# A change to a kernel

A Trainium2 kernel in Tile. Each change is traced through the code before it is run; then its result is given, and at the end why.

## The inputs

From the reference program:

~~~python
D_MODEL = 1024
BATCH = 1
SEQ = 256
DEPTH = 2
D_MIX = 2 * D_MODEL
D_SSD = D_MIX // 2
SSD_HEAD_DIM = 64
SSD_HEADS = D_SSD // SSD_HEAD_DIM
SSD_GROUPS = 2
SSD_HEADS_PER_GROUP = SSD_HEADS // SSD_GROUPS
SSD_STATE = 128
SSD_CHUNK = 128
CONV_WIDTH = 4
D_CONV = D_SSD + 2 * SSD_GROUPS * SSD_STATE
D_SGU = D_MIX - D_SSD
SGU_HEAD_DIM = 128
SGU_HEADS = D_SGU // SGU_HEAD_DIM
SGU_CHUNK = 128
D_IN_PROJ = D_SSD + D_CONV + SSD_HEADS + 2 * D_SGU
D_FF = 3584
N_EXPERTS = 8
TOP_K = 2
N_DENSE = (DEPTH + 1) // 2
N_MOE = DEPTH // 2
EPS = 1e-6
kernel_name = 'hymba_style_ssd_gmlp_moe_trunk'
_drawn_inputs = setup_inputs
def setup_inputs(seed: int = 0) -> dict:
    key = jax.random.key(seed)
    ks = jax.random.split(key, 24)
    f32 = jnp.float32
    def nrm(k, shape, scale):
        return jax.random.normal(k, shape, f32) * scale
    def gain(k, shape):
        return 1.0 + 0.02 * jax.random.normal(k, shape, f32)
    dt0 = jnp.exp(jax.random.uniform(ks[5], (DEPTH, SSD_HEADS), f32, np.log(1e-3), np.log(1e-1)))
    dt_bias = dt0 + jnp.log(-jnp.expm1(-dt0))
    a_log = jnp.log(jax.random.uniform(ks[6], (DEPTH, SSD_HEADS), f32, 1.0, 16.0))
    return {
        'x': jax.random.normal(ks[0], (BATCH, SEQ, D_MODEL), f32),
        'norm_mix_g': gain(ks[1], (DEPTH, D_MODEL)),
        'w_in': nrm(ks[2], (DEPTH, D_MODEL, D_IN_PROJ), D_MODEL ** -0.5),
        'conv_w': nrm(ks[3], (DEPTH, CONV_WIDTH, D_CONV), CONV_WIDTH ** -0.5),
        'conv_b': nrm(ks[4], (DEPTH, D_CONV), 0.02),
        'dt_bias': dt_bias,
        'a_log': a_log,
        'd_skip': gain(ks[7], (DEPTH, SSD_HEADS)),
        'ssd_norm_g': gain(ks[8], (DEPTH, D_SSD)),
        'sgu_norm_g': gain(ks[9], (DEPTH, D_SGU)),
        'sgu_norm_b': nrm(ks[10], (DEPTH, D_SGU), 0.02),
        'w_spatial': nrm(ks[11], (DEPTH, SGU_HEADS, SGU_CHUNK, SGU_CHUNK), SGU_CHUNK ** -0.5),
        'b_spatial': gain(ks[12], (DEPTH, SGU_HEADS, SGU_CHUNK)),
        'sgu_out_g': gain(ks[13], (DEPTH, D_SGU)),
        'w_out': nrm(ks[14], (DEPTH, D_MIX, D_MODEL), D_MIX ** -0.5),
        'norm_ffn_g': gain(ks[15], (DEPTH, D_MODEL)),
        'ffn_w_gate': nrm(ks[16], (N_DENSE, D_MODEL, D_FF), D_MODEL ** -0.5),
        'ffn_w_up': nrm(ks[17], (N_DENSE, D_MODEL, D_FF), D_MODEL ** -0.5),
        'ffn_w_down': nrm(ks[18], (N_DENSE, D_FF, D_MODEL), D_FF ** -0.5),
        'moe_w_router': nrm(ks[19], (N_MOE, D_MODEL, N_EXPERTS), D_MODEL ** -0.5),
        'moe_w_gate': nrm(ks[20], (N_MOE, N_EXPERTS, D_MODEL, D_FF), D_MODEL ** -0.5),
        'moe_w_up': nrm(ks[21], (N_MOE, N_EXPERTS, D_MODEL, D_FF), D_MODEL ** -0.5),
        'moe_w_down': nrm(ks[22], (N_MOE, N_EXPERTS, D_FF, D_MODEL), D_FF ** -0.5),
        'final_norm_g': gain(ks[23], (D_MODEL,)),
    }
def setup_inputs(seed=0):
    import zlib
    import numpy as np
    out = dict(_drawn_inputs(seed))
    spreads = {}
    factors = {'d_skip': 2.914, 'sgu_norm_g': 4.143, 'sgu_norm_b': 2.927, 'final_norm_g': 2.905}
    for name, (base, spread) in spreads.items():
        noise = np.random.default_rng([zlib.crc32(name.encode()), seed]).standard_normal(out[name].shape)
        drawn = base * np.exp(spread * noise) if base else spread * noise
        out[name] = __import__('jax').numpy.asarray(drawn.astype(out[name].dtype))
    for name, factor in factors.items():
        out[name] = (out[name] * factor).astype(out[name].dtype)
    return out
~~~

## The kernel

This version passes the check below.

~~~python
from contextlib import ExitStack, nullcontext
import concourse.bass as bass
import concourse.tile as tile
from concourse import mybir
from concourse._compat import with_exitstack
F32 = mybir.dt.float32
F32R = mybir.dt.float32r
BF16 = mybir.dt.bfloat16
I32 = mybir.dt.int32
AF = mybir.ActivationFunctionType
ALU = mybir.AluOpType
AX = mybir.AxisListType
PSUM = bass.MemoryType.PSUM
P = 128
T = 256
DM = 1024
DFF = 3584
NE = 8
DEPTH = 2
EPS = 1e-6
RW = 96
SILU = 3
MUL = 1
EV = 3
WARM = 48
PRIO = 400
URGENT = 1500
C_XS = 1024
C_BC = 2048
C_DT = 2560
C_U = 2576
C_V = 3600
class Trunk:
    def __init__(self, ctx, tc, a, out, taps=None):
        self.ctx, self.tc, self.nc, self.a, self.out = ctx, tc, tc.nc, a, out
        self.taps = taps or {}
        ctx_pool = lambda **k: ctx.enter_context(tc.tile_pool(**k))
        self.cp = ctx_pool(name="const", bufs=1)
        self.rp = ctx_pool(name="raw", bufs=1)
        self.wp = ctx_pool(name="split", bufs=1)
        self.ps = ctx_pool(name="psum", bufs=4, space=PSUM)
        self.slots, self.order, self.splits = [], [], []
        self.add_slots(self.rp, "raw", 2)
        self.n = 0
    def name(self, s):
        self.n += 1
        return f"{s}{self.n}"
    def tap(self, key, t):
        if key in self.taps:
            self.nc.gpsimd.dma_start(self.taps[key], t)
    def bank(self, tag="ps"):
        return self.ps.tile([P, 512], F32, tag=tag, name=self.name(tag))
    def constants(self, tp):
        nc, cp = self.nc, self.cp
        d = tp.tile([P, P], I32, name="diff")
        nc.gpsimd.iota(d, pattern=[[1, P]], base=0, channel_multiplier=-1)
        self.ident = cp.tile([P, P], F32, name="ident")
        nc.vector.tensor_scalar(self.ident, d, 0.0, None, op0=ALU.is_equal)
        self.le = cp.tile([P, P], F32, name="le")
        nc.vector.tensor_scalar(self.le, d, 0.0, None, op0=ALU.is_ge)
        self.lt = tp.tile([P, P], F32, name="lt")
        nc.vector.tensor_scalar(self.lt, d, 0.0, None, op0=ALU.is_gt)
        self.gt_r = cp.tile([P, P], F32R, name="gt")
        nc.vector.tensor_scalar(self.gt_r, d, 0.0, None, op0=ALU.is_lt)
        self.ones_r = cp.tile([P, P], F32R, name="ones")
        nc.vector.tensor_scalar(self.ones_r, d, -float(2 * P), None, op0=ALU.is_gt)
        self.gt, self.ones = self.gt_r.bitcast(F32), self.ones_r.bitcast(F32)
        s = tp.tile([P, P], I32, name="sloti")
        nc.gpsimd.iota(s, pattern=[[1, P]], base=1, channel_multiplier=0)
        self.slot = cp.tile([P, P], F32, name="slot")
        nc.vector.tensor_copy(self.slot, s)
        self.pair = cp.tile([48, 16], F32, name="pair")
        nc.vector.tensor_add(self.pair, self.ident[0:48, 0:16], self.ident[0:48, 32:48])
        self.lt_b = cp.tile([P, P], BF16, name="lt_b")
        nc.vector.tensor_copy(self.lt_b, self.lt)
        self.ones_b = cp.tile([P, P], BF16, name="ones_b")
        nc.vector.memset(self.ones_b, 1.0)
        self.eps = cp.tile([P, 1], F32, name="eps")
        nc.vector.memset(self.eps, EPS)
        self.warm(AF.Sqrt, self.eps)
        self.keep_warm(WARM)
    def params(self, tp):
        nc, cp, a = self.nc, self.cp, self.a
        rows = tp.tile([P, 2, P], F32, tag="cb", bufs=2, name="prow")
        nc.vector.memset(rows, 0.0)
        self.col = {}
        r = 0
        for key, k in (("ssd_norm_g", 8), ("sgu_out_g", 8), ("conv_b", 12), ("norm_ffn_g", 8)):
            n = 2 * k
            nc.sync.dma_start(rows[r:r + n, 0, :], a[key].rearrange("l (k p) -> (l k) p", p=P))
            self.col[key] = (0, r, k)
            r += n
        nc.sync.dma_start(rows[0:96, 1, :], a["conv_w"].rearrange("l w (k p) -> (l w k) p", p=P))
        sm = tp.tile([P, 3, 32], F32, tag="cb", bufs=2, name="smallbc")
        for i, key in enumerate(("dt_bias", "a_log", "d_skip")):
            nc.sync.dma_start(sm[:, i, :], a[key].rearrange("l h -> (l h)").partition_broadcast(P))
        return rows, sm
    def columns(self, rows, sm):
        nc, cp = self.nc, self.cp
        self.pcol = cp.tile([P, 2, P], F32, name="pcol")
        b = self.bank("acc")
        for i in range(2):
            nc.tensor.transpose(b[:, i * P:(i + 1) * P], rows[:, i, :], self.ident)
        nc.vector.tensor_copy(self.pcol, b[:, :2 * P].rearrange("p (a b) -> p a b", a=2))
        self.dtb = cp.tile([P, 32], F32, name="dtb")
        nc.vector.tensor_copy(self.dtb, sm[:, 0, :])
        self.ea = cp.tile([P, 32], F32, name="ea")
        nc.scalar.activation(self.ea, sm[:, 1, :], AF.Exp)
        self.dcol = cp.tile([P, 16], F32, name="dcol")
        dv = sm[:, 2, :].rearrange("p (x two) -> p x two", two=2)
        nc.vector.tensor_copy(self.dcol[0:64, :], dv[0:64, :, 0])
        nc.vector.tensor_copy(self.dcol[64:128, :], dv[64:128, :, 1])
    def pc(self, key, l, k):
        _, r, n = self.col[key]
        c = r + l * n + k
        return self.pcol[:, 0, c:c + 1]
    def cw(self, l, w, k):
        c = (l * 4 + w) * 12 + k
        return self.pcol[:, 1, c:c + 1]
    def bcast(self, pool, src, tag="bc", bufs=2, queue=None):
        t = pool.tile([P, DM], F32, tag=tag, bufs=bufs, name=self.name(tag))
        (queue or self.nc.gpsimd).dma_start(t, src.partition_broadcast(P))
        return t
    def next_gain(self, src, queue=None):
        self.gain = self.bcast(self.cp, src, "gain", 1, queue)
    def add_slots(self, pool, tag, n):
        self.slots += [(pool, f"{tag}{i}") for i in range(n)]
    def drop_slots(self, pool):
        self.slots = [s for s in self.slots if s[0] is not pool]
    def wload(self, view, k, c, pieces=1):
        slot = self.slots.pop(0)
        self.slots.append(slot)
        pool, tag = slot
        t = pool.tile([P, 4096], F32, tag=tag, name=self.name("raw"))
        t = t.rearrange("p (k c) -> p k c", k=k)
        for i in range(pieces):
            ks = slice(i * k // pieces, (i + 1) * k // pieces)
            self.nc.sync.dma_start(t[:, ks, :], view[:, ks, :])
        return t
    def load_cols(self, w, c0, pieces=1):
        return self.wload(w[:, c0:c0 + 512].rearrange("(k p) c -> p k c", p=P), 8, 512, pieces)
    def load_rows(self, w, r0, pieces=1):
        return self.wload(w[r0:r0 + 512, :].rearrange("(k p) c -> p k c", p=P), 4, 1024, pieces)
    def split(self, src, shape):
        nc = self.nc
        hi = self.wp.tile([P] + shape, F32R, tag="whi", bufs=4, name=self.name("whi"))
        lo = self.wp.tile([P] + shape, F32R, tag="wlo", bufs=4, name=self.name("wlo"))
        first, second = self.order.pop(0)() if self.order else (None, None)
        with self.tc.high_priority(offset=self.ahead):
            with self.behind(first):
                a = nc.scalar.copy(hi, src)
            with self.behind(second):
                b = nc.vector.tensor_sub(lo, src, hi.bitcast(F32))
        self.splits = self.splits[-3:] + [(a, b)]
        return hi, lo
    def behind(self, ins):
        return nullcontext() if ins is None else self.tc.issue_after(ins.ins)
    def subs_cols(self, raw):
        for j in range(4):
            hi, lo = self.split(raw[:, 2 * j:2 * j + 2, :], [2, 512])
            for kk in range(2):
                yield 2 * j + kk, hi[:, kk, :], lo[:, kk, :]
    def subs_rows(self, raw):
        for k in range(4):
            hi, lo = self.split(raw[:, k, :], [1024])
            yield k, hi, lo
    def mm3(self, out, sh, sl, mh, ml, start, stop, skip=False):
        mm = self.nc.tensor.matmul
        mm(out, sh, mh, start=start, stop=False, skip_group_check=skip)
        mm(out, sh, ml, start=False, stop=False, skip_group_check=skip)
        self.last_mm = mm(out, sl, mh, start=False, stop=stop, skip_group_check=skip)
        return self.last_mm
    def proj_T(self, raw, x, tag="ps"):
        xh, xl = x
        b = [self.bank(tag) for _ in range(2)]
        for k, hi, lo in self.subs_cols(raw):
            for f in range(4):
                self.mm3(b[f // 2][:, (f % 2) * T:(f % 2 + 1) * T],
                         hi[:, f * P:(f + 1) * P], lo[:, f * P:(f + 1) * P],
                         xh[:, k, :], xl[:, k, :],
                         start=(k == 0 and f % 2 == 0), stop=(k == 7), skip=True)
        return b
    def proj_tok(self, raw, x, ntok=2, tag="ps", by_token=False, between=None):
        xh, xl = x
        b = [self.bank(tag) for _ in range(ntok)]
        subs = self.subs_cols(raw)
        for group, toks in self.walk(subs, ntok, by_token):
            for t in toks:
                ts = slice(t * P, (t + 1) * P)
                if t == 1 and between is not None:
                    between()
                for k, hi, lo in group:
                    self.mm3(b[t], xh[:, k, ts], xl[:, k, ts], hi, lo, start=(k == 0), stop=(k == 7))
        return b
    @staticmethod
    def walk(subs, ntok, by_token):
        if by_token:
            yield list(subs), range(ntok)
        else:
            for s in subs:
                yield [s], range(ntok)
    def down(self, raw, x, k0, acc, first, last, ntok=2):
        xh, xl = x
        ns = [slice(n * 512, (n + 1) * 512) for n in range(2)]
        outer = [(t, range(2)) for t in range(ntok)] if last and ntok > 1 else None
        subs = self.subs_rows(raw)
        after = None
        for group in ([list(subs)] if outer else ([x] for x in subs)):
            for t, halves in outer or [(t, range(2)) for t in range(ntok)]:
                ts = slice(t * P, (t + 1) * P)
                with self.behind(after if outer else None):
                    for k, hi, lo in group:
                        for n in halves:
                            after = self.mm3(acc[t][n], xh[:, k0 + k, ts], xl[:, k0 + k, ts], hi[:, ns[n]], lo[:, ns[n]],
                                             start=(first and k == 0), stop=(last and k == 3))
    def split_psum(self, hi, lo, b):
        return self.nc.scalar.copy(hi, b), self.nc.vector.tensor_sub(lo, b, hi.bitcast(F32))
    def warm(self, func, after):
        j = self.cp.tile([P, 1], F32, tag="junk", name=self.name("junk"))
        self.nc.scalar.activation(j, after, func, scale=0.0, bias=self.ones[:, 0:1])
    def keep_warm(self, n):
        b = self.bank()
        for _ in range(n):
            self.nc.tensor.matmul(b[:, :P], self.ones_b, self.lt_b, start=True, stop=True)
    def rstd(self, pool, ss, n, name):
        r = pool.tile([P, 1], F32, tag="rstd", bufs=8, name=self.name(name))
        self.sqrt = self.nc.scalar.activation(r, ss, AF.Sqrt, bias=self.eps, scale=1.0 / n)
        self.nc.vector.reciprocal(r, r)
        return r
    def rstd_vec(self, pool, ss, n, name):
        nc = self.nc
        w = ss.shape[-1]
        t = [pool.tile([P, w], F32, tag=f"nw{i}", bufs=2, name=self.name(name)) for i in range(3)]
        x, y, z = t
        nc.vector.tensor_scalar(x, ss, 1.0 / n, EPS, op0=ALU.mult, op1=ALU.add)
        yi = y.bitcast(I32)
        nc.vector.tensor_scalar(yi, x.bitcast(I32), 1, None, op0=ALU.logical_shift_right)
        nc.vector.tensor_scalar(yi, yi, -1.0, float(0x5f3759df), op0=ALU.mult, op1=ALU.add)
        for _ in range(3):
            nc.vector.tensor_mul(z, y, y)
            nc.vector.scalar_tensor_tensor(z, z, -0.5, x, op0=ALU.mult, op1=ALU.mult)
            nc.vector.scalar_tensor_tensor(y, z, 1.5, y, op0=ALU.add, op1=ALU.mult)
        return y
    def rms_scale(self, pool, c, scratch):
        ss = pool.tile([P, 1], F32, tag="ss", bufs=4, name=self.name("ss"))
        self.nc.scalar.activation(scratch, self.h[:, c, :], AF.Square, accum_out=ss)
        return self.rstd(pool, ss, DM, "rn")
    def norm_T(self, pool, g, xh, xl, hn):
        sqrt, scale, (hi, lo) = self._norm_T(pool, g, xh, xl, hn, 0)
        added = []
        def add():
            added.append(self.rest(self.splits[-1][1]))
            return sqrt, lo
        self.order = [lambda: (sqrt, scale), add] + [lambda: (hi, added[0])] * 2
        return lambda: self._norm_T(pool, g, xh, xl, hn, 1, hi)
    def _norm_T(self, pool, g, xh, xl, hn, c, after=None):
        nc = self.nc
        with self.tc.high_priority(offset=URGENT):
            with self.behind(after):
                r = self.rms_scale(pool, c, hn[:, c, :])
            sqrt = self.sqrt
            scale = nc.vector.scalar_tensor_tensor(hn[:, c, :], self.h[:, c, :], r, g, op0=ALU.mult, op1=ALU.mult)
            for q in range(2):
                b = self.bank()
                for k in range(4):
                    kk = 4 * q + k
                    nc.tensor.transpose(b[:, k * P:(k + 1) * P], hn[:, c, kk * P:(kk + 1) * P], self.ident)
                bv = b.rearrange("p (k t) -> p k t", k=4)
                d = slice(4 * q, 4 * q + 4), slice(c * P, (c + 1) * P)
                last = self.split_psum(xh[:, d[0], d[1]], xl[:, d[0], d[1]], bv)
        return sqrt, scale, last
    def conv(self, mp, l, b, f0, dst):
        nc = self.nc
        acc = mp.tile([P, 2, T], F32, tag="cacc", bufs=2, name=self.name("cacc"))
        for i in range(2):
            k = f0 + i
            src = b[:, i * T:(i + 1) * T]
            nc.scalar.activation(acc[:, i, :], src, AF.Identity, scale=self.cw(l, 3, k), bias=self.pc("conv_b", l, k))
            for s in range(1, 4):
                nc.vector.scalar_tensor_tensor(acc[:, i, s:], src[:, :T - s], self.cw(l, 3 - s, k),
                                               acc[:, i, s:], op0=ALU.mult, op1=ALU.add)
        nc.scalar.activation(dst, acc, AF.Silu)
    def router(self, l, i):
        nc = self.nc
        self.wr = self.cp.tile([P, 7 * NE + RW], F32, name="wr")
        nc.vector.memset(self.wr[:, 8 * NE:], 0.0)
        wr = self.wr[:, 0:8 * NE].rearrange("p (k e) -> p k e", k=8)
        nc.gpsimd.dma_start(wr, self.a["moe_w_router"][i].rearrange("(k p) e -> p k e", p=P))
        _, r0, n = self.col["norm_ffn_g"]
        g = self.pcol[:, 0, r0 + l * n:r0 + l * n + n, None]
        nc.vector.tensor_tensor(wr, wr, g.to_broadcast([P, 8, NE]), op=ALU.mult)
    def softplus_dt(self, mp, l, b):
        nc = self.nc
        tl = lambda s: mp.tile([P, 2, 16], F32, tag=s, name=self.name(s))
        hb = lambda t: t[:, None, l * 16:(l + 1) * 16].to_broadcast([P, 2, 16])
        x, ab, u, den, s, s2, q, dt, da = (tl("dt" + str(i)) for i in range(9))
        nc.vector.tensor_add(x, b, hb(self.dtb))
        nc.vector.scalar_tensor_tensor(ab, x, -1.0, x, op0=ALU.mult, op1=ALU.max)
        nc.scalar.activation(u, ab, AF.Exp, scale=-1.0)
        nc.vector.tensor_scalar(den, u, 2.0, None, op0=ALU.add)
        nc.vector.reciprocal(den, den)
        nc.vector.tensor_mul(s, u, den)
        nc.vector.tensor_mul(s2, s, s)
        nc.vector.tensor_scalar(q, s2, 1.0 / 15.0, None, op0=ALU.mult)
        for k in (13, 11, 9, 7, 5, 3):
            nc.vector.scalar_tensor_tensor(q, q, 1.0 / k, s2, op0=ALU.add, op1=ALU.mult)
        nc.vector.scalar_tensor_tensor(q, q, 1.0, s, op0=ALU.add, op1=ALU.mult)
        nc.vector.tensor_scalar(dt, x, 0.0, None, op0=ALU.max)
        nc.vector.scalar_tensor_tensor(dt, q, 2.0, dt, op0=ALU.mult, op1=ALU.add)
        nc.vector.scalar_tensor_tensor(da, dt, -1.0, hb(self.ea), op0=ALU.mult, op1=ALU.mult)
        return dt, da
    def sum_sq(self, mp, y, c, ss_bank, col):
        nc = self.nc
        ys = y[:, :, c * P:(c + 1) * P]
        sq = mp.tile([P, 8, P], F32, tag="sq", bufs=1, name=self.name("sq"))
        nc.scalar.activation(sq, ys, AF.Square)
        red = mp.tile([P, P], F32, tag="red", bufs=2, name=self.name("red"))
        nc.vector.tensor_reduce(red, sq.rearrange("p k t -> p t k"), axis=AX.X, op=ALU.add)
        nc.tensor.matmul(ss_bank[:, col:col + 1], red, self.ones[:, 0:1], start=True, stop=True)
    def split_y(self, y, yh, yl, key, l):
        nc = self.nc
        for k in range(8):
            g = self.pc(key, l, k)
            nc.scalar.activation(yh[:, k, :], y[:, k, :], AF.Identity, scale=g)
            nc.vector.scalar_tensor_tensor(yl[:, k, :], y[:, k, :], g, yh[:, k, :].bitcast(F32),
                                           op0=ALU.mult, op1=ALU.subtract)
    def mixer(self, l, mp, sp):
        nc, a = self.nc, self.a
        w_in, w_out = a["w_in"][l], a["w_out"][l]
        big = lambda s, tag=None, bufs=1, dt=F32: mp.tile([P, 8, T], dt, tag=tag or s, bufs=bufs, name=self.name(s))
        xh, xl = (self.mx.tile([P, 8, T], F32R, tag=s, name=self.name(s)) for s in ("xh", "xl"))
        hn = mp.tile([P, 2, DM], F32, tag="u", name=self.name("hn"))
        raws = [self.load_cols(w_in, C_V, 4)]
        rows = self.params(sp) if l == 0 else None
        raws.append(self.load_cols(w_in, C_V + 512))
        dma = (nc.sync if l == 0 else nc.gpsimd).dma_start
        wd = sp.tile([P, 8, 16], F32, tag="wd", name=self.name("wd"))
        ws = sp.tile([P, 8, P], F32, tag="xde", name=self.name("ws"))
        bsp = sp.tile([P, 8, P], F32, tag="bsp", name=self.name("bsp"))
        vg, vb = (sp.tile([P, DM], F32, tag="bc", bufs=2, name=self.name("bc")) for _ in range(2))
        dma(ws, a["w_spatial"][l].rearrange("h i j -> i h j"))
        dma(wd, w_in[:, C_DT:C_DT + 16].rearrange("(k p) c -> p k c", p=P))
        dma(vg, a["sgu_norm_g"][l].partition_broadcast(P))
        dma(vb, a["sgu_norm_b"][l].partition_broadcast(P))
        dma(bsp, a["b_spatial"][l].partition_broadcast(P))
        if l:
            second = self.norm_T(sp, self.gain, xh, xl, hn)
        else:
            second = None
            for c in range(2):
                _, _, (hi, lo) = self._norm_T(sp, self.gain, xh, xl, hn, c)
                if c == 0:
                    self.order = [lambda after=(hi, lo): after]
        x = (xh, xl)
        v = sp.tile([P, 2, DM], F32, tag="hv", name=self.name("v"))
        def v_half(j):
            self.ahead = PRIO if l or j else 0
            b = self.proj_tok(raws[j], x, by_token=(l > 0 and j == 0), between=None if j else second)
            for t in range(2):
                nc.scalar.activation(v[:, t, 512 * j:512 * j + 512], b[t], AF.Gelu)
        v_half(0)
        self.next_gain(a["norm_ffn_g"][l])
        if rows is not None:
            self.columns(*rows)
        nc.gpsimd.affine_select(ws, ws, pattern=[[0, 8], [-1, P]], compare_op=ALU.is_ge, fill=0.0,
                                base=0, channel_multiplier=1)
        wsT = sp.tile([P, 8, P], F32, tag="wsT", name=self.name("wsT"))
        for q in range(2):
            b = self.bank("acc")
            with self.behind(self.last_mm):
                for i in range(4):
                    nc.tensor.transpose(b[:, i * P:(i + 1) * P], ws[:, 4 * q + i, :], self.ident)
            nc.vector.tensor_copy(wsT[:, 4 * q:4 * q + 4, :], b.rearrange("p (h i) -> p h i", h=4))
        v_half(1)
        mv = sp.tile([P, 2, 2], F32, tag="mv", name=self.name("mv"))
        for t in range(2):
            st = sp.tile([P, 2, 6], F32, tag="bst", bufs=2, name=self.name("bst"))
            for j in range(2):
                nc.vector.bn_stats(st[:, j, :], v[:, t, 512 * j:512 * j + 512])
            nc.vector.bn_aggr(mv[:, t, :], st)
        shift = sp.tile([P, 2], F32, tag="dt0", name=self.name("shift"))
        nc.vector.tensor_scalar(shift, mv[:, :, 0], -1.0, None, op0=ALU.mult)
        for t in range(2):
            nc.scalar.activation(v[:, t, :], v[:, t, :], AF.Identity, bias=shift[:, t:t + 1])
        r = self.rstd_vec(sp, mv[:, :, 1], 1.0, "rv")
        for t in range(2):
            nc.vector.scalar_tensor_tensor(v[:, t, :], v[:, t, :], r[:, t:t + 1], vg, op0=ALU.mult, op1=ALU.mult)
            nc.vector.tensor_add(v[:, t, :], v[:, t, :], vb)
        u = big("u")
        for c in range(2):
            cs = slice(c * P, (c + 1) * P)
            for q in range(2):
                b = self.bank("acc")
                for i in range(4):
                    hd = 4 * q + i
                    nc.tensor.matmul(b[:, i * P:(i + 1) * P], v[:, c, hd * P:(hd + 1) * P], wsT[:, hd, :], start=True, stop=True)
                nc.vector.tensor_add(u[:, 4 * q:4 * q + 4, cs], b.rearrange("p (h i) -> p h i", h=4), bsp[:, 4 * q:4 * q + 4, :])
        bcT = sp.tile([P, 4, T], F32, tag="bcT", name=self.name("bcT"))
        b = self.proj_T(self.load_cols(w_in, C_BC), x)
        for i in range(2):
            self.conv(sp, l, b[i], 8 + 2 * i, bcT[:, 2 * i:2 * i + 2, :])
        if l % 2:
            self.router(l, l // 2)
        xs = big("xs")
        xdt = sp.tile([P, 2, DM], F32, tag="xdt", name=self.name("xdt"))
        for j in range(2):
            b = self.proj_T(self.load_cols(w_in, C_XS + 512 * j), x)
            for i in range(2):
                f0 = 4 * j + 2 * i
                self.conv(sp, l, b[i], f0, xs[:, f0:f0 + 2, :])
        wdt = mp.tile([P, 8, P], F32R, tag="yh", name=self.name("wdt"))
        nc.gpsimd.memset(wdt.bitcast(F32), 0.0)
        self.split_psum(wdt[:, :, 0:16], wdt[:, :, 32:48], wd)
        b = self.bank("acc")
        for k in range(8):
            for n in range(2):
                nc.tensor.matmul(b[:, :T], wdt[:, k, :], x[n][:, k, :], start=(k + n == 0), stop=(k + n == 8))
        dtT = sp.tile([48, T], F32, tag="btok", name=self.name("dtT"))
        nc.vector.tensor_copy(dtT, b[0:48, :T])
        b = self.bank("acc")
        for t in range(2):
            nc.tensor.matmul(b[:, 16 * t:16 * t + 16], dtT[:, t * P:(t + 1) * P], self.pair, start=True, stop=True)
        dt, da = self.softplus_dt(sp, l, b[:, :32].rearrange("p (c h) -> p c h", c=2))
        sc = lambda s: sp.tile([P, 16, P], F32, tag="sc", bufs=2, name=self.name(s))
        dec = []
        dah = sp.tile([P, 2, 16], F32R, tag="dt1", name=self.name("dah"))
        dal = sp.tile([P, 2, 16], F32, tag="dt3", name=self.name("dal"))
        nc.scalar.copy(dah, da)
        nc.vector.tensor_sub(dal, da, dah.bitcast(F32))
        def seg(b, w, e, q):
            for n in range(2):
                m = e[q // 2][:, n, 4 * (q % 2):4 * (q % 2) + 4, :].rearrange("p h t -> p (h t)")
                nc.tensor.matmul(b, w, m, start=(n == 0), stop=(n == 1))
        btok = sp.tile([P, 2 * P], F32, tag="btok", name=self.name("btok"))
        cexp = None
        for c in range(2):
            cs = slice(c * P, (c + 1) * P)
            e = []
            for g in range(2):
                both = mp.tile([P, 2, 8, P], F32R, tag=("yh", "yl")[g], name=self.name("e"))
                nc.vector.tensor_tensor(both[:, 0], self.le[:, None, :].to_broadcast([P, 8, P]),
                                        dah.bitcast(F32)[:, c, 8 * g:8 * g + 8, None].to_broadcast([P, 8, P]), op=ALU.mult)
                for i in range(8):
                    nc.scalar.activation(both[:, 1, i, :], self.le, AF.Copy, scale=dal[:, c, 8 * g + i:8 * g + i + 1])
                e.append(both)
            d = sc("d")
            for q in range(4):
                b = self.bank("acc")
                seg(b, self.gt_r, e, q)
                nc.scalar.activation(d[:, 4 * q:4 * q + 4, :], b.rearrange("p (h t) -> p h t", h=4), AF.Exp)
            cb = sp.tile([P, 2, P], F32, tag="cb", bufs=2, name=self.name("cb"))
            b = self.bank("acc")
            for gr in range(2):
                nc.tensor.matmul(b[:, gr * P:(gr + 1) * P], bcT[:, gr, cs], bcT[:, 2 + gr, cs], start=True, stop=True)
            for gr in range(2):
                nc.vector.tensor_mul(cb[:, gr, :], b[:, gr * P:(gr + 1) * P], self.le)
                nc.vector.tensor_mul(d[:, 8 * gr:8 * gr + 8, :], d[:, 8 * gr:8 * gr + 8, :],
                                     cb[:, gr:gr + 1, :].to_broadcast([P, 8, P]))
            dec.append(d)
            if c == 1:
                cexp = sc("cexp")
                for q in range(4):
                    b = self.bank("acc")
                    seg(b, self.ones_r, e, q)
                    nc.scalar.activation(cexp[:, 4 * q:4 * q + 4, :], b.rearrange("p (h t) -> p h t", h=4), AF.Exp)
                for gr in range(2):
                    nc.vector.tensor_mul(cexp[:, 8 * gr:8 * gr + 8, :], cexp[:, 8 * gr:8 * gr + 8, :],
                                         bcT[:, 2 + gr:3 + gr, cs].to_broadcast([P, 8, P]))
            for q in range(2):
                b = self.bank("acc")
                for i in range(4):
                    nc.tensor.transpose(b[:, i * P:(i + 1) * P], xs[:, 4 * q + i, cs], self.ident)
                nc.vector.tensor_tensor(xdt[:, c, 512 * q:512 * q + 512].rearrange("p (h e) -> p h e", h=8),
                                        b.rearrange("p (h e) -> p h e", h=8),
                                        dt[:, c, 8 * q:8 * q + 8, None].to_broadcast([P, 8, 64]), op=ALU.mult)
            if c == 0:
                b = self.bank("acc")
                nc.tensor.matmul(b[:, :16], self.gt, da[:, 0, :], start=True, stop=True)
                dte = sp.tile([P, 16], F32, tag="dte", name=self.name("dte"))
                nc.scalar.activation(dte, b[:, :16], AF.Exp)
                b = self.bank("acc")
                for gr in range(2):
                    nc.tensor.transpose(b[:, gr * P:(gr + 1) * P], bcT[:, gr, cs], self.ident)
                nc.scalar.copy(btok, b[:, :2 * P])
                xde = sp.tile([P, DM], F32, tag="xde", name=self.name("xde"))
                nc.vector.tensor_tensor(xde.rearrange("p (h e) -> p h e", h=16),
                                        xdt[:, 0, :].rearrange("p (h e) -> p h e", h=16),
                                        dte[:, :, None].to_broadcast([P, 16, 64]), op=ALU.mult)
                prev = sp.tile([P, DM], F32, tag="prev", name=self.name("prev"))
                for gr in range(2):
                    b = self.bank("acc")
                    nc.tensor.matmul(b, btok[:, gr * P:(gr + 1) * P], xde[:, 512 * gr:512 * gr + 512], start=True, stop=True)
                    nc.scalar.copy(prev[:, 512 * gr:512 * gr + 512], b)
            for q in range(2):
                b = self.bank("acc")
                for i in range(4):
                    for j in range(2):
                        hd = 2 * (4 * q + i) + j
                        o = b[64 * j:64 * j + 64, i * P:(i + 1) * P]
                        hs = slice(hd * 64, hd * 64 + 64)
                        nc.tensor.matmul(o, xdt[:, c, hs], d[:, hd, :], start=True, stop=(c == 0))
                        if c == 1:
                            nc.tensor.matmul(o, prev[:, hs], cexp[:, hd, :], start=False, stop=True)
                for i in range(4):
                    f = 4 * q + i
                    nc.vector.scalar_tensor_tensor(xs[:, f, cs], xs[:, f, cs], self.dcol[:, l * 8 + f:l * 8 + f + 1],
                                                   b[:, i * P:(i + 1) * P], op0=ALU.mult, op1=ALU.add)
        return x, xs, u
    def mixer_out(self, l, mp, xpool, x, xs, u):
        nc, a = self.nc, self.a
        w_in, w_out = a["w_in"][l], a["w_out"][l]
        big = lambda s, tag=None, bufs=1, dt=F32: mp.tile([P, 8, T], dt, tag=tag or s, bufs=bufs, name=self.name(s))
        for j in range(2):
            b = self.proj_T(self.load_cols(w_in, C_U + 512 * j), x)
            for i in range(2):
                f0 = 4 * j + 2 * i
                ug = self.mb.tile([P, 2, T], F32, tag="zu", bufs=2, name=self.name("ug"))
                nc.scalar.activation(ug, b[i].rearrange("p (f t) -> p f t", f=2), AF.Gelu)
                nc.vector.tensor_mul(u[:, f0:f0 + 2, :], u[:, f0:f0 + 2, :], ug)
        gh, gl = big("gh", "yh", dt=F32R), big("gl", "yl", dt=F32R)
        self.split_y(u, gh, gl, "sgu_out_g", l)
        for j in range(2):
            b = self.proj_T(self.load_cols(w_in, 512 * j), x)
            for i in range(2):
                f0 = 4 * j + 2 * i
                z = self.mb.tile([P, 2, T], F32, tag="zu", bufs=2, name=self.name("z"))
                nc.scalar.activation(z, b[i].rearrange("p (f t) -> p f t", f=2), AF.Silu)
                nc.vector.tensor_mul(xs[:, f0:f0 + 2, :], xs[:, f0:f0 + 2, :], z)
        self.add_slots(xpool, "rawx", 4)
        self.slots = self.slots[2:] + self.slots[:2]
        acc = [[self.bank("acc") for _ in range(2)] for _ in range(2)]
        for j in range(2):
            self.down(self.load_rows(w_out, DM + 512 * j), (gh, gl), 4 * j, acc, j == 0, j == 1)
        ssb = self.bank()
        for c in range(2):
            self.sum_sq(self.mb, u, c, ssb, c)
        r = self.rstd_vec(self.mb, ssb[:, 0:2], DM, "rg")
        yh, yl = (self.mx.tile([P, 8, T], F32R, tag=s, name=self.name(s)) for s in ("xh", "xl"))
        self.split_y(xs, yh, yl, "ssd_norm_g", l)
        self.add_h(acc, r)(None)
        ssb = self.bank("acc")
        for c in range(2):
            self.sum_sq(self.mb, xs, c, ssb, c)
        r = self.rstd_vec(self.cp, ssb[:, 0:2], DM, "rs")
        acc = [[self.bank() for _ in range(2)] for _ in range(2)]
        self.warm(AF.Sqrt, r[:, 0:1])
        for j in range(2):
            self.down(self.load_rows(w_out, 512 * j), (yh, yl), 4 * j, acc, j == 0, j == 1)
        self.rest = self.add_h(acc, r)
    def add_h(self, acc, r=None):
        self._add_h(acc, r, 0)
        return lambda after: self._add_h(acc, r, 1, after)
    def _add_h(self, acc, r, t, after=None):
        nc = self.nc
        with self.tc.high_priority(offset=URGENT), self.behind(after):
            for n in range(2):
                hs = self.h[:, t, n * 512:(n + 1) * 512]
                if r is None:
                    ins = nc.vector.tensor_add(hs, acc[t][n], hs)
                else:
                    ins = nc.vector.scalar_tensor_tensor(hs, acc[t][n], r[:, t:t + 1], hs, op0=ALU.mult, op1=ALU.add)
        return ins
    def ffn(self, l, i, fp):
        nc, a = self.nc, self.a
        wg, wu, wd = a["ffn_w_gate"][i], a["ffn_w_up"][i], a["ffn_w_down"][i]
        xh = fp.tile([P, 8, T], F32R, name=self.name("fxh"))
        xl = fp.tile([P, 8, T], F32R, name=self.name("fxl"))
        hn = fp.tile([P, 2, DM], F32, name=self.name("fhn"))
        second = self.norm_T(fp, self.gain, xh, xl, hn)
        x = (xh, xl)
        acc = [[self.bank("acc") for _ in range(2)] for _ in range(2)]
        nch = DFF // 512
        pend = None
        def turn(hh, hl, sg):
            for q in range(2):
                b = self.bank()
                for k in range(4):
                    nc.tensor.transpose(b[:, k * P:(k + 1) * P], sg[:, q, k * P:(k + 1) * P], self.ident)
                ts = slice(q * P, (q + 1) * P)
                self.split_psum(hh[:, :, ts], hl[:, :, ts], b.rearrange("p (k t) -> p k t", k=4))
        for c in range(nch + 1):
            cur = None
            if c < nch:
                hh = fp.tile([P, 4, T], F32R, tag="hh", bufs=2, name=self.name("hh"))
                hl = fp.tile([P, 4, T], F32R, tag="hl", bufs=2, name=self.name("hl"))
                sg = fp.tile([P, 2, 512], F32, tag="sg", bufs=2, name=self.name("sg"))
                proj = (lambda raw, between=None: self.proj_tok(raw, x, by_token=True, between=between)) if c == 0 else (
                    lambda raw, between: self.proj_T(raw, x))
                bg = proj(self.load_cols(wg, 512 * c), second)
                if c == 1:
                    turn(*pend, sg0)
                if c == 0:
                    self.next_gain(a["norm_mix_g"][l + 1])
                for q in range(2):
                    nc.scalar.activation(sg[:, q, :], bg[q], AF.Silu)
                bu = proj(self.load_cols(wu, 512 * c), None)
                for q in range(2):
                    nc.vector.tensor_mul(sg[:, q, :], bu[q], sg[:, q, :])
                    if c == 0:
                        sg0 = sg
                    else:
                        s = slice(2 * q, 2 * q + 2)
                        self.split_psum(hh[:, s, :], hl[:, s, :], sg[:, q, :].rearrange("p (f t) -> p f t", f=2))
                if c == nch - 1:
                    self.warm(AF.Sqrt, hh[:, 3, T - 1:T].bitcast(F32))
                cur = (hh, hl)
            if pend is not None:
                self.down(self.load_rows(wd, 512 * (c - 1)), pend, 0, acc, c == 1, c == nch)
            pend = cur
        self.rest = self.add_h(acc)
    def moe(self, l, i, ep):
        nc, a = self.nc, self.a
        hn = ep.tile([P, 2, DM], F32, name="mhn")
        xt = [ep.tile([P, 8, P], F32, tag=s, name="mxt") for s in ("exh", "exl")]
        tl = lambda s, dt=F32: ep.tile([P, 2, NE], dt, name=s)
        gates, mask, pos = tl("gates"), tl("mask", BF16), tl("pos")
        with self.tc.high_priority(offset=URGENT):
            finish = self.route(ep, hn, xt, self.wr, gates, mask)
            b = self.bank()
            nc.tensor.matmul(b[:, 0:NE], self.lt_b, mask[:, 0, :], start=True, stop=True)
            nc.tensor.matmul(b[:, NE:2 * NE], self.ones_b, mask[:, 0, :], start=True, stop=False)
            nc.tensor.matmul(b[:, NE:2 * NE], self.lt_b, mask[:, 1, :], start=False, stop=True)
            nc.vector.scalar_tensor_tensor(pos, b[:, :2 * NE].rearrange("p (c e) -> p c e", c=2), 1.0, mask,
                                           op0=ALU.add, op1=ALU.mult)
            first = self.gather(ep, hn, pos[:, :, 0:1])
            finish()
        self.order = [lambda: (None, None)] * 2 + [lambda: (self.sqrt, self.chosen)] * 2
        self.tap("gates", gates)
        self.tap("pos", pos)
        b = self.bank()
        for t in range(2):
            nc.tensor.matmul(b[:, 0:NE], self.ones_b, mask[:, t, :], start=(t == 0), stop=(t == 1))
        cmax = ep.tile([P, 1], F32, name="cmax")
        nc.vector.tensor_reduce(cmax, b[:, 0:NE], axis=AX.X, op=ALU.max)
        cint = ep.tile([P, 1], I32, name="cint")
        nc.vector.tensor_copy(cint, cmax)
        pos2 = tl("pos2")
        nc.vector.tensor_scalar(pos2, pos, -float(P), None, op0=ALU.add)
        most = nc.values_load(cint[0:1, 0:1], min_val=0, max_val=T)
        w = a["moe_w_gate"][i], a["moe_w_up"][i], a["moe_w_down"][i]
        self.experts(ep, hn, pos, gates, *w, range(NE), first)
        self.finish(ep)
        with self.tc.If(most > P):
            self.experts(ep, hn, pos2, gates, *w, range(NE))
            self.finish(ep)
    def finish(self, ep):
        nc = self.nc
        o = [ep.tile([P, DM], F32, tag=s, name=self.name("o")) for s in ("exl", "ey")]
        ss = ep.tile([P, 2, 2], F32, tag="ssf", name=self.name("ssf"))
        halves = [slice(512 * n, 512 * n + 512) for n in range(2)]
        for n in range(2):
            for c in range(2):
                nc.scalar.activation(o[c][:, halves[n]], self.h[:, c, halves[n]], AF.Square, accum_out=ss[:, c, n:n + 1])
        for c in range(2):
            nc.vector.tensor_add(ss[:, c, 0:1], ss[:, c, 0:1], ss[:, c, 1:2])
            r = self.rstd(ep, ss[:, c, 0:1], DM, "rn")
            for n in range(2):
                nc.vector.scalar_tensor_tensor(o[c][:, halves[n]], self.h[:, c, halves[n]], r, self.gain[:, halves[n]],
                                               op0=ALU.mult, op1=ALU.mult)
                nc.sync.dma_start(self.out[0, c * P:(c + 1) * P, halves[n]], o[c][:, halves[n]])
    def route(self, ep, hn, xt, wr, gates, mask):
        nc = self.nc
        lg = ep.tile([P, 2, NE], F32, name="lg")
        lower = ep.tile([P, NE, NE], F32, tag="esg", name="lower")
        e = self.slot[:, :NE]
        nc.vector.tensor_tensor(lower, e[:, None, :].to_broadcast([P, NE, NE]),
                                e[:, :, None].to_broadcast([P, NE, NE]), op=ALU.is_lt)
        for c in range(2):
            for q in range(2):
                b = self.bank()
                for k in range(4):
                    kk = 4 * q + k
                    nc.tensor.transpose(b[:, k * P:(k + 1) * P], self.h[:, c, kk * P:(kk + 1) * P], self.ident)
                (nc.vector.tensor_copy if q else nc.scalar.copy)(xt[c][:, 4 * q:4 * q + 4, :], b.rearrange("p (k t) -> p k t", k=4))
            if c == 0:
                self.rest(None)
        rs = []
        for c in range(2):
            with self.behind(self.sqrt if c else None):
                rs.append(self.rms_scale(ep, c, hn[:, c, :]))
        self.warm(AF.Exp, rs[1])
        sqrt = self.sqrt
        for c in range(2):
            b = self.bank()
            for k in range(8):
                mm = nc.tensor.matmul(b[:, 0:RW], xt[c][:, k, :], wr[:, NE * k:NE * k + RW], start=(k == 0), stop=(k == 7))
            nc.vector.tensor_scalar(lg[:, c, :], b[:, 0:NE], rs[c], None, op0=ALU.mult)
            scale = nc.vector.scalar_tensor_tensor(hn[:, c, :], self.h[:, c, :], rs[c], self.gain, op0=ALU.mult, op1=ALU.mult)
        with self.behind(mm):
            self.keep_warm(36)
        tl = lambda s: ep.tile([P, 2, NE], F32, name=self.name(s))
        col = lambda s: ep.tile([P, 2], F32, name=self.name(s))
        wide = lambda t: t[:, :, None].to_broadcast([P, 2, NE])
        pairs = [P, 2, NE, NE]
        tt = nc.vector.tensor_tensor
        both = ep.tile([P, 2, P], F32, tag="sel", name="pairs")
        gt, eq = (both[:, n, :].rearrange("p (t i j) -> p t i j", t=2, i=NE) for n in range(2))
        theirs, own = lg[:, :, None, :].to_broadcast(pairs), lg[:, :, :, None].to_broadcast(pairs)
        place = tl("place")
        tt(eq, theirs, own, op=ALU.is_equal)
        tt(gt, theirs, own, op=ALU.is_gt)
        tt(eq, eq, lower[:, None, :, :].to_broadcast(pairs), op=ALU.mult)
        tt(gt, gt, eq, op=ALU.add)
        nc.vector.tensor_reduce(place, gt, axis=AX.X, op=ALU.add)
        nc.vector.tensor_scalar(mask, place, 1.5, None, op0=ALU.is_lt)
        def finish():
            pick, top = [tl("pick") for _ in range(2)], [col("top") for _ in range(2)]
            for n in range(2):
                nc.vector.tensor_scalar(pick[n], place, float(n), None, op0=ALU.is_equal)
                at = tl("at")
                tt(at, pick[n], lg, op=ALU.mult)
                nc.vector.tensor_reduce(top[n], at, axis=AX.X, op=ALU.add)
            e2, w1, w2 = col("e2"), col("w1"), col("w2")
            nc.vector.tensor_sub(e2, top[1], top[0])
            nc.scalar.activation(e2, e2, AF.Exp)
            nc.vector.tensor_scalar(w1, e2, 1.0, None, op0=ALU.add)
            nc.vector.reciprocal(w1, w1)
            nc.vector.tensor_mul(w2, e2, w1)
            for n, w in ((0, w1), (1, w2)):
                tt(pick[n], pick[n], wide(w), op=ALU.mult)
            nc.vector.tensor_add(gates, pick[0], pick[1])
        return finish
    def gather(self, ep, hn, pos):
        nc = self.nc
        sel = ep.tile([P, 2, P], F32, tag="sel", name=self.name("sel"))
        self.chosen = nc.vector.tensor_tensor(sel, self.slot[:, None, :].to_broadcast([P, 2, P]),
                                              pos.to_broadcast([P, 2, P]), op=ALU.is_equal)
        xh = ep.tile([P, 8, P], F32R, tag="exh", name=self.name("exh"))
        xl = ep.tile([P, 8, P], F32R, tag="exl", name=self.name("exl"))
        for q in range(2):
            b = self.bank()
            for k in range(4):
                kk = 4 * q + k
                for t in range(2):
                    nc.tensor.matmul(b[:, k * P:(k + 1) * P], hn[:, t, kk * P:(kk + 1) * P], sel[:, t, :],
                                     start=(t == 0), stop=(t == 1))
            s = slice(4 * q, 4 * q + 4)
            self.split_psum(xh[:, s, :], xl[:, s, :], b.rearrange("p (k t) -> p k t", k=4))
        selT = ep.tile([P, 2, P], F32R, tag="selT", bufs=2, name=self.name("selT"))
        b = self.bank()
        for t in range(2):
            nc.tensor.transpose(b[:, t * P:(t + 1) * P], sel[:, t, :], self.ident)
        nc.scalar.copy(selT, b[:, :2 * P].rearrange("p (c t) -> p c t", c=2))
        return (xh, xl), selT
    def scatter(self, ep, acc, selT, gate, final):
        nc = self.nc
        halves = [slice(512 * n, 512 * n + 512) for n in range(2)]
        y = [None, None]
        def take(n):
            y[n] = ep.tile([P, 2, 512], F32R, tag="exh" if final and n else "ey", name=self.name("ey"))
            self.split_psum(y[n][:, 0, :], y[n][:, 1, :], acc[0][n])
        def give(n):
            for t in range(2):
                b = self.bank()
                nc.tensor.matmul(b, selT[:, t, :], y[n][:, 0, :], start=True, stop=False)
                nc.tensor.matmul(b, selT[:, t, :], y[n][:, 1, :], start=False, stop=True)
                hs = self.h[:, t, halves[n]]
                nc.vector.scalar_tensor_tensor(hs, b, gate[:, t, :], hs, op0=ALU.mult, op1=ALU.add)
        take(0)
        if final:
            take(1)
        yield
        give(0)
        if not final:
            take(1)
            yield
        give(1)
    def experts(self, ep, hn, pos, gates, wg, wu, wd, which, first=None):
        nc = self.nc
        nch = DFF // 512
        e0, end = which[0], which[-1] + 1
        ready = {e0: first or self.gather(ep, hn, pos[:, :, e0:e0 + 1])}
        pend, tail = None, None
        def turned(sg, late=True):
            b = self.bank()
            with self.behind(self.last_mm if late else None):
                for k in range(4):
                    nc.tensor.transpose(b[:, k * P:(k + 1) * P], sg[:, k * P:(k + 1) * P], self.ident)
            return b
        def halved(b, after=(None, None)):
            hh = ep.tile([P, 4, P], F32R, tag="ehh", name=self.name("ehh"))
            hl = ep.tile([P, 4, P], F32R, tag="ehl", name=self.name("ehl"))
            with self.tc.high_priority(offset=URGENT), self.behind(after[0]), self.behind(after[1]):
                self.split_psum(hh, hl, b.rearrange("p (k t) -> p k t", k=4))
            return hh, hl
        for e, c in [(e, c) for e in which for c in range(nch)] + [(end, 0)]:
            cur = None
            if e < end:
                x, selT = ready[e]
                near_end = e == end - 1 and c == nch - 1
                pieces = 4 if e == end - 1 and c >= nch - 3 else 1
                bg = self.proj_tok(self.load_cols(wg[e], 512 * c, pieces), x, 1)[0]
                if pend is not None:
                    pend = pend[:2] + (turned(pend[2]), pend[3])
                sg = ep.tile([P, 512], F32, tag="esg", name=self.name("esg"))
                bu = self.proj_tok(self.load_cols(wu[e], 512 * c, pieces), x, 1)[0]
                if pend is not None:
                    pend = pend[:2] + (halved(pend[2], self.splits[EV]), pend[3])
                with self.tc.high_priority(offset=URGENT), self.behind(self.splits[SILU][0]):
                    nc.scalar.activation(sg, bg, AF.Silu)
                if c == nch - 1 and e + 1 < end:
                    ready[e + 1] = self.gather(ep, hn, pos[:, :, e + 1:e + 2])
                if near_end:
                    with self.tc.high_priority(offset=URGENT):
                        nc.vector.tensor_mul(sg, bu, sg)
                    early = halved(turned(sg, False))
                    self.warm(AF.Sqrt, early[0][:, 3, P - 1:P].bitcast(F32))
            if tail is not None:
                next(tail, None)
            if pend is not None:
                pe, pch, hT, pselT = pend
                if pch == 0:
                    acc = [[self.bank("acc") for _ in range(2)]]
                self.down(self.load_rows(wd[pe], 512 * pch, pieces), hT, 0, acc, pch == 0, pch == nch - 1, 1)
                if e == end and first is not None:
                    self.next_gain(self.a["final_norm_g"], nc.sync)
                if pch == nch - 1:
                    tail = self.scatter(ep, acc, pselT, gates[:, :, pe:pe + 1], e == end)
                    next(tail)
            if e < end:
                if not near_end:
                    with self.tc.high_priority(offset=URGENT), self.behind(None if pend is None else self.splits[MUL][1]):
                        nc.vector.tensor_mul(sg, bu, sg)
                cur = (e, c, early if near_end else sg, selT)
            pend = cur
        next(tail, None)
    def run(self):
        nc, tc, a = self.nc, self.tc, self.a
        self.rest = lambda after: None
        self.h = self.cp.tile([P, 2, DM], F32, name="h")
        nc.sync.dma_start(self.h[:, 0, :], a["x"][0, 0:P, :])
        self.gain = self.cp.tile([P, DM], F32, tag="gain", name="gain")
        nc.sync.dma_start(self.gain, a["norm_mix_g"][0].partition_broadcast(P))
        nc.sync.dma_start(self.h[:, 1, :], a["x"][0, P:2 * P, :])
        with tc.tile_pool(name="setup", bufs=1, side="right") as tp:
            self.constants(tp)
        for l in range(DEPTH):
            last = l == DEPTH - 1
            pool = lambda s: tc.tile_pool(name=f"{s}{l}", bufs=1, reuse_waits="tile")
            with pool("mixa") as mp, pool("mixb") as self.mb, pool("mixx") as self.mx:
                with tc.tile_pool(name=f"ssd{l}", bufs=1, side="right", reuse_waits="tile") as sp:
                    st = self.mixer(l, mp, sp)
                xp = tc.tile_pool(name=f"raw{l}", bufs=1, side="right", reuse_waits="tile")
                xpool = xp.__enter__()
                self.mixer_out(l, mp, xpool, *st)
            self.tap(f"mix{l}", self.h)
            if l % 2 == 0:
                with pool("ffn") as fp:
                    self.ffn(l, l // 2, fp)
                self.tap(f"ffn{l}", self.h)
            else:
                with pool("rawe") as rp, pool("moe") as ep:
                    self.add_slots(rp, "rawe", 2)
                    self.moe(l, l // 2, ep)
                    self.drop_slots(rp)
            self.drop_slots(xpool)
            xp.__exit__(None, None, None)
@with_exitstack
def trunk_kernel(ctx: ExitStack, tc: tile.TileContext, ins, out, taps=None):
    Trunk(ctx, tc, ins, out, taps).run()
_INS = ['x', 'norm_mix_g', 'w_in', 'conv_w', 'conv_b', 'dt_bias', 'a_log', 'd_skip', 'ssd_norm_g',
        'sgu_norm_g', 'sgu_norm_b', 'w_spatial', 'b_spatial', 'sgu_out_g', 'w_out', 'norm_ffn_g',
        'ffn_w_gate', 'ffn_w_up', 'ffn_w_down', 'moe_w_router', 'moe_w_gate', 'moe_w_up',
        'moe_w_down', 'final_norm_g']
def kernel(**inputs):
    import numpy as np
    import concourse.bacc as bacc
    from concourse.bass_utils import run_bass_kernel_spmd
    nc = bacc.Bacc("TRN2", target_bir_lowering=False, num_devices=1)
    arrays, ins = {}, {}
    for name in _INS:
        arr = np.ascontiguousarray(inputs[name])
        arrays[f"in_{name}_dram"] = arr
        ins[name] = nc.dram_tensor(f"in_{name}_dram", arr.shape, mybir.dt.from_np(arr.dtype), kind="ExternalInput").ap()
    out = nc.dram_tensor("out_0_dram", (1, T, DM), F32, kind="ExternalOutput").ap()
    with tile.TileContext(nc) as tc:
        trunk_kernel(tc, ins, out)
    r = run_bass_kernel_spmd(nc, [arrays], core_ids=[0])
    return r.results[0]["out_0_dram"]
~~~

## The check

Each version is built for the chip and then run in the instruction-level simulator with its race detector on. The run must end, and the outputs must be finite and agree with the reference within bounds. A version can fail by a data race, a semaphore race, a deadlock, NaN or inf, wrong values, a read of memory that it has not written, or a refusal by the build. The simulator fills memory that was never written with NaN and refuses most reads of bytes that still belong to an earlier tile. Tile gives a tile its slot at its first write; tiles of one tag take their slots in the order in which the code first writes them, while other ready work may be reordered; a deadlock over slots is found when the kernel is built.

## Change 1, to the kernel above

~~~diff
--- before.py
+++ after.py
@@ -22,6 +22,7 @@
 SILU = 3
 MUL = 1
 EV = 3
+WAIT = 4
 WARM = 48
 PRIO = 400
 URGENT = 1500
@@ -781,7 +782,7 @@
             hh = ep.tile([P, 4, P], F32R, tag="ehh", name=self.name("ehh"))
             hl = ep.tile([P, 4, P], F32R, tag="ehl", name=self.name("ehl"))
             with self.tc.high_priority(offset=URGENT), self.behind(after[0]), self.behind(after[1]):
-                self.split_psum(hh, hl, b.rearrange("p (k t) -> p k t", k=4))
+                self.halved = self.split_psum(hh, hl, b.rearrange("p (k t) -> p k t", k=4))
             return hh, hl
         for e, c in [(e, c) for e in which for c in range(nch)] + [(end, 0)]:
             cur = None
@@ -804,7 +805,7 @@
                     with self.tc.high_priority(offset=URGENT):
                         nc.vector.tensor_mul(sg, bu, sg)
                     early = halved(turned(sg, False))
-                    self.warm(AF.Sqrt, early[0][:, 3, P - 1:P].bitcast(F32))
+                    self.order = [lambda: (None, None)] * WAIT + [lambda: self.halved]
             if tail is not None:
                 next(tail, None)
             if pend is not None:
@@ -812,6 +813,9 @@
                 if pch == 0:
                     acc = [[self.bank("acc") for _ in range(2)]]
                 self.down(self.load_rows(wd[pe], 512 * pch, pieces), hT, 0, acc, pch == 0, pch == nch - 1, 1)
+                if e == end:
+                    with self.behind(self.splits[-1][0]):
+                        self.warm(AF.Sqrt, self.eps)
                 if e == end and first is not None:
                     self.next_gain(self.a["final_norm_g"], nc.sync)
                 if pch == nch - 1:
~~~

### Trace

1. The hunks in order.
 - New constant `WAIT = 4`.
 - `halved` stores the pair returned by `split_psum` in `self.halved`; tags `ehh`, `ehl`, one PSUM bank of tag `ps`.
 - In the `near_end` block the `warm(AF.Sqrt, early[0]...)` goes; `self.order` becomes four `(None, None)` entries and one lambda that returns `self.halved`.
 - After `down`, if `e == end`, a new `warm(AF.Sqrt, self.eps)` behind `self.splits[-1][0]`; tag `junk` in `cp`, one slot.

2. Names. Inside `experts`, `halved` is a local function, and `self.halved` is an attribute; the class has no method called `halved`, so nothing is shadowed. `split_psum` returns `(nc.scalar.copy(...), nc.vector.tensor_sub(...))`, an ACT instruction and a DVE instruction. In `split`, `first` goes with the ACT copy and `second` with the DVE subtraction, so the engines match. `behind` reads `ins.ins`, the same attribute used for every other entry.

3. Who consumes the order list? The near-end trip is e=7, c=6. Its gate and up projections are already split before the block, so the next `split` calls come from `down`. In that trip `pend` is (7, 5): `subs_rows` makes 4 splits, which pop the four `(None, None)`. Then the trip (8, 0) runs `down` for chunk 6: its first split pops the lambda, the other three find the list empty. Is anything left from before? `moe` sets four entries, and the first projection of expert 0 consumes all four, so the overwrite loses nothing.

4. Does the lambda's edge form a cycle? Split 1 of the final `down` gets its copy behind the ACT copy of `halved`, and its subtraction behind the DVE one. Those `halved` instructions were traced in trip (7, 6), earlier than the split. They need the transposes of `sg`, which need `bu`, which needs the eight projection splits already traced. But slots: `whi`/`wlo` have 4 each. The final split's first write waits for release of the tile four before it, the first of the chunk 5 `down`, whose matmuls read `pend` (7,5), `hT`. Does `halved` (early) write `ehh`, one slot, while chunk 5's `hT` holds it? Yes: `ehh` bufs=1, so early's copy waits for every chunk 5 `down` matmul that reads that tile. Those matmuls need the chunk 5 splits, which carry `(None, None)`. They do not wait for early.

5. Is early's tile then first written before chunk 5 matmuls in code order, and was that so before? `early = halved(turned(sg, False))` already stood here with `ehh` requested while chunk 5's `down` was traced afterwards. The release of chunk 5's `ehh` depends on all its accessors, among them the `down` matmuls, traced later. The scheduler can hold early's copy and go on to the down matmuls, provided nothing on them waits for early. Formerly the removed warm read `early[0]`, and it too sat waiting. Now the warm is elsewhere, so this hold has one fewer dependent.

6. With WAIT=4, the chunk 5 splits number exactly 4 (`for k in range(4)`), so the lambda never lands on chunk 5. A lambda on the fourth chunk 5 split would have closed a cycle: early waits for release, release waits for the matmul, that for the split, that for early. The count misses it by exactly one.

7. Other queue entries in the near-end trip: `next(tail, None)` has no live tail there (expert 6's tail finished by c=1 or so). `acc` is untouched.

8. New warm. Its input `self.eps` is written by `memset` in `constants`; `self.ones[:, 0:1]` is the bias, also written there; scale 0.0 gives sqrt(1). `junk` has one slot; each use writes it once, so Tile orders write after write. It is behind `self.splits[-1][0]`, the last copy of the final `down`. That copy needs a `whi` slot freed by chunk 5's fourth subpiece, whose matmuls were traced already. The warm's edge is on ACT only, and no instruction waits on the warm except a later junk write. No cycle.

9. Second call under `tc.If(most > P)`. `self.order` is set and spent the same way inside the block; after the first call the list is empty. `self.splits[-1]` then belongs to the same block, since its `down` has just run. `e == end` holds there too. Nothing leaks: the lambda was popped before `finish`.

10. Late lambda binding. `self.halved` is read when popped at (8, 0). In that trip `e < end` is false, so no `halved(...)` call intervenes; it is early's pair. Both edges point backwards in trace order. Arithmetic is unchanged; only the Sqrt table preload moves, and the build places table loads before activations, so values hold.

11. Forecast: a pass. The riskiest new item is the edge from the first final-chunk split onto early's `ehh` write, which waits for chunk 5's release; `[lambda: (None, None)] * WAIT` with four splits in `subs_rows` keeps every chunk 5 split free of it.

Verdict before the run: it passes the check (chance of passing: 92 in 100).

### Result

The version passed the check.

## Why change 1 passed

A near version deadlocked:

~~~text
DeadlockException: Deadlock detected!
Tile ehh2763_14346 (needed by I-14348, InstTensorCopy from kernel.py::218) is waiting for a slot of tag 'ehh' of pool 'moe1' (bufs=1); all of that tag's slots are held by ehh2760_14335.
If the tiles on a line above must be live at the same time, raise bufs= for their tag or give some of them another tag.
  line 880, in kernel: with tile.TileContext(nc) as tc:
~~~

From that version to this one:

~~~diff
--- before.py
+++ after.py
@@ -23,5 +23,5 @@
 MUL = 1
 EV = 3
-WAIT = 3
+WAIT = 4
 WARM = 48
 PRIO = 400
~~~

The new order list could most easily have broken in the trip e = 7, c = 6. `early = halved(turned(sg, False))` needs tag `ehh`, which has one slot in pool `moe1`. Chunk 5's tile holds that slot until the last matmul of chunk 5's `down` that reads it. Nothing those matmuls need may therefore wait for early's pair.

The line that keeps this is `self.order = [lambda: (None, None)] * WAIT + [lambda: self.halved]` with `WAIT = 4`. `subs_rows` runs `for k in range(4)`, and each `split` pops one entry. Chunk 5 takes the four empty entries, and the lambda reaches the first split of chunk 6's `down`.

With `WAIT = 3` the lambda reaches chunk 5's fourth split. That split waits for early's copy, early's copy waits for the slot, and the slot waits for the matmuls of that same split. The message shows this slot wait: `ehh2763_14346`, needed by I-14348, an `InstTensorCopy`, waits for a slot of `ehh` with bufs=1, held by `ehh2760_14335`. These are likely early's tile and chunk 5's tile. The message does not print the edge from `self.order`; the one differing line supplies it.

The deciding rule comes from the code and the message: an instruction must not wait for a write that needs a slot its own consumers have yet to release.

The trace in hindsight. Step 6 decided it, with the slot wait from step 4: four splits, four empty entries, and a cycle if the lambda came one entry sooner. The near version's deadlock confirms that cycle.

Step 5 is false in "this hold has one fewer dependent". One warm is removed, but the lambda puts two instructions behind early's pair, the copy and the subtraction of chunk 6's first split, so there is one more.

Step 7 is false in "finished by c=1 or so". Expert 6's tail is made at c = 0, yields again at c = 1 and ends with `give(1)` at c = 2. It is still spent before c = 6.

The pass settles the doubts about the list and the moved warm in the build and the simulator; the chip is not run.

To carry over. When ordering edges are handed out by a counted list, count the pops up to the edge and check that it does not land on work that must finish before the awaited tile can get its single slot.
